# A change to a kernel

A Trainium2 kernel in raw Bass. Each change is traced through the code before it is run; then its result is given, and at the end why.

## The inputs

From the reference program:

~~~python
D_MODEL = 1024
BATCH = 1
SEQ = 256
DEPTH = 1
N_DIFF_HEADS = 4
DIFF_HEAD_DIM = 64
DIFF_V_DIM = 2 * DIFF_HEAD_DIM
DIFF_WIDTH = N_DIFF_HEADS * DIFF_V_DIM
N_MLSTM_HEADS = 4
MLSTM_QK_DIM = 64
MLSTM_V_DIM = 128
MLSTM_WIDTH = N_MLSTM_HEADS * MLSTM_V_DIM
MIX_WIDTH = DIFF_WIDTH + MLSTM_WIDTH
CONV_WIDTH = 4
CHUNK = 64
Q_BLOCK = 128
D_FF = 4 * D_MODEL
ROPE_THETA = 10000.0
EPS = 1e-6
IN_SIZES = (
    N_DIFF_HEADS * 2 * DIFF_HEAD_DIM,
    N_DIFF_HEADS * 2 * DIFF_HEAD_DIM,
    DIFF_WIDTH,
    N_MLSTM_HEADS * MLSTM_QK_DIM,
    N_MLSTM_HEADS * MLSTM_QK_DIM,
    MLSTM_WIDTH,
    MLSTM_WIDTH,
    N_MLSTM_HEADS,
    N_MLSTM_HEADS,
)
IN_WIDTH = sum(IN_SIZES)
IN_OFFSETS = tuple(int(o) for o in np.cumsum(IN_SIZES)[:-1])
CONV_CH = 2 * N_MLSTM_HEADS * MLSTM_QK_DIM
DEPTH_2 = 2
N_HEADS = 16
HEAD_DIM = D_MODEL // N_HEADS
ROPE_DIM = HEAD_DIM // 4
ROPE_THETA_2 = 500000.0
ATTN_SCALE = HEAD_DIM ** -0.5
N_DIL = len(DILATED_PAIRS)
BAND_BLOCK = 128
def setup_inputs(seed=0):
    out = dict(first_inputs(seed))
    for name, value in second_inputs(seed + 1).items():
        if name != "x":
            out[name + "_2"] = value
    return out
def setup_inputs(seed=0):
    import zlib
    import numpy as np
    out = dict(_drawn_inputs(seed))
    spreads = {}
    factors = {'conv_b': 5.146,
     'b_igate': 8.0,
     'lambda_q2': 5.863,
     'lambda_k2': 8.0,
     'a_q_norm_2': 5.524,
     'a_k_norm_2': 6.022,
     'b_q_norm_2': 7.272,
     'b_k_norm_2': 7.165,
     'ffn_conv_b_2': 8.0,
     'lambda_q1': 8.0,
     'lambda_k1': 8.0}
    for name, (base, spread) in spreads.items():
        noise = np.random.default_rng([zlib.crc32(name.encode()), seed]).standard_normal(out[name].shape)
        drawn = base * np.exp(spread * noise) if base else spread * noise
        out[name] = __import__('jax').numpy.asarray(drawn.astype(out[name].dtype))
    for name, factor in factors.items():
        out[name] = (out[name] * factor).astype(out[name].dtype)
    return out
~~~

## The kernel

This version passes the check below. Parts that the changes do not touch are left out, as marked.

~~~python
from contextlib import ExitStack, contextmanager
import numpy as np
import concourse.bass as bass
import concourse.mybir as mybir
F32 = mybir.dt.float32
F32R = mybir.dt.float32r
ALU = mybir.AluOpType
ACT = mybir.ActivationFunctionType
AX = mybir.AxisListType
P = 128
S = 256
TOK = S // P
D = 1024
KT = D // P
HD = 64
# ... lines 16 to 21 left out
VD = 128
# ... lines 23 to 27 left out
ROT = 16
# ... lines 29 to 32 left out
HP = P // 2
# ... lines 34 to 37 left out
def constant_tables():
# ... lines 39 to 42 left out
    src = np.arange(P)
# ... lines 44 to 55 left out
    for qt in range(TOK):
        mask_a[:, qt, 0:S] = allowed(0, token_at[qt * P:(qt + 1) * P][:, None], token_at[None, :])
        for half in range(2):
            own = token_at[qt * P + half * HP:qt * P + (half + 1) * HP]
# ... lines 60 to 63 left out
    row, col = np.arange(P)[:, None], np.arange(P)[None, :]
# ... lines 65 to 69 left out
        both = np.stack([np.cos(ang), np.sin(ang)])
# ... lines 71 to 73 left out
        both = rope(500000.0, ROT, tokens).transpose(0, 2, 1, 3)
# ... lines 75 to 90 left out
class Plan:
    def __init__(self, stages):
        self.stage, tally, self.nq = {}, {}, 0
        for s in stages:
            s.base = dict(tally)
            s.q0 = self.nq
            per = dict(s.counts)
# ... lines 98 to 115 left out
    def at(self, s, key, k, i=0):
        per = s.per.get(key, 0) if s.trips > 1 else 0
        v = s.base.get(key, 0) + k
        return v if per == 0 else i * per + v
    def filled(self, s, name, i=0):
        bank, n = s.use[name]
        return self.at(s, ("bank", bank), n + 1, i)
    def free(self, s, name, i=0):
        bank, n = s.use[name]
# ... lines 125 to 130 left out
LS_BANKS, LO_BANKS = (3, 6, 7, 3), (4, 6, 7, 5)
# ... lines 132 to 137 left out
def norm_stage(name, banks, scale=None, **more):
    uses = [(f"h{j}", banks[j]) for j in range(4)] + ([("scale", scale)] if scale is not None else [])
    return Stage(name, uses=uses, counts={"hiT": 8, "mh": 4, "ms": 2, "rstd": 2, "ln_norm": 2, **more})
def fine_stage(name, banks, scale, **more):
    uses = [(f"h{k}", banks[k % 4]) for k in range(8)] + [("scale", scale)]
# ... lines 143 to 145 left out
def row_out_quarters():
    return [None] * 3 + ["r2"] + [None] * 3 + ["r3"]
def row_out_uses():
    return [("r0", 0), ("r2", 2), ("r1", 1), ("r3", 3)]
def attention_uses(n):
    out = []
# ... lines 152 to 167 stand in the diff
        uses=[("dq0", 0), ("dq1", 1), ("gate_t", 7), ("dk0", 2), ("dk1", 3)]
        + [("mqk0", 4), ("mqk1", 5), ("mqk2", 6), ("mqk3", 7)]
        + [("dv0", 0), ("dv1", 1), ("qt0", 6), ("qt1", 7), ("kt0", 6), ("kt1", 7)],
        quarters=[None] * 3 + ["dq1"] + [None] * 3 + ["dk1"] + up_quarters("mqk") + [None] * 3 + ["dv1"],
        counts={"gates": 5, "lnf": 2, "gate_w": 2, "rot": 4, "cv": 4, "conv": 4, "ecv": 1, "mqk": 2, "dve_step": 13,
                "act_step": 2})
    uses = [("mv0", 2), ("mv1", 3), ("gate_m", 0), ("mo0", 0), ("mo1", 1)]
    for u in range(2 * NH1):
        uses += [(f"sA{u}", 6), (f"sB{u}", 7), (f"p{u}", 4), (f"o{u}", 5)]
# ... lines 177 to 235 left out
def blocks_kernel(nc, ins, out, at_const, at_col, at_row):
    plan = make_plan()
    st = plan.stage
    at, filled, free = plan.at, plan.filled, plan.free
    with ExitStack() as ctx:
        def sb(name, shape, dt=F32):
            return ctx.enter_context(nc.sbuf_tensor(name, shape, dt))
        def sem(name):
            return ctx.enter_context(nc.semaphore(name))
        ps = ctx.enter_context(nc.psum_tensor("ps", [P, 8, 512], F32))
# ... lines 246 to 253 left out
        u32 = sb("u32", [P, 4 * S])
        u_hi = sb("u_hi", [P, 4 * S], F32R)
        u_lo = sb("u_lo", [P, 4 * S], F32R)
        hid = sb("hid", [P, 4, S])
        qT = sb("qT", [P, 12, S])
        oT_hi = sb("oT_hi", [P, KT, S], F32R)
        oT_lo = sb("oT_lo", [P, KT, S], F32R)
        kT = sb("kT", [P, 12, S])
        vv = sb("vv", [P, TOK, 1536])
        sm = sb("sm", [P, 2, 512])
        prob = sb("prob", [P, 3, 512])
        pts = sb("pts", [P, 2, 512])
# ... lines 266 to 272 stand in the diff
        small = sb("small", [P, 256])
        gt_in = sb("gt_in", [P, KT * 8])
        atok = sb("atok", [P, 3, TOK, 4])
        tabs = sb("tabs", [P, 8, TOK, 2, ROT])
        gq = sb("gq", [P, 8])
# ... lines 278 to 281 left out
        def col(name, j=None, n=1):
            a, w = at_col[name]
            return cols[:, a:a + w] if j is None else cols[:, a + j:a + j + n]
# ... lines 285 to 287 left out
        ident = const("ident")
        gm = xn[0:4, :, :].rearrange("p t (r s) -> p (t r) s", s=S)
        scaled = o_sb[:, 0, :].rearrange("p (f s) -> p f s", s=S)
        rbc = o_sb[:, 1, TOK * P:TOK * P + S]
        second = xn[:, 1, :].rearrange("p (f s) -> p f s", s=S)
        summed = xn[:, 0, :].rearrange("p (f s) -> p f s", s=S)
        rope_r = o_sb[:, 1, 512:512 + 64 * TOK].rearrange("p (c t d) -> p c t d", c=2, t=TOK)
# ... lines 295 to 305 stand in the diff
        cell = {}
        def stat(name, n=1):
            if name not in cell:
                cell[name] = (sum(m for _, m in cell.values()), n)
            a, m = cell[name]
            return small[:, a:a + m]
        mqkT = kT[:, 4:8, :]
        turned_keys = prob
# ... lines 314 to 318 left out
        def v_own(qt, half):
            a = 512 + half * 512
            return vv[:, qt, a:a + 512]
# ... lines 322 to 325 left out
        def vm(tok):
            return vv[:, tok, 512:512 + 4 * 132].rearrange("p (h c) -> p h c", c=132)
        full = [sem(f"full{b}") for b in range(8)]
        drained = [sem(f"drained{b}") for b in range(8)]
        loaded = [sem(f"loaded{q}") for q in range(SLOTS)]
        hi_done = [sem(f"hi_done{q}") for q in range(SLOTS)]
        lo_done = [sem(f"lo_done{q}") for q in range(SLOTS)]
        used = [sem(f"used{q}") for q in range(SLOTS)]
        s = {n: sem(n) for n in (
            "x_in00", "x_in01", "x_in10", "x_in11", "ident_in", "gain_in", "cols_in", "const_in", "const_late", "rows_in",
# ... lines 336 to 342 stand in the diff
            return drained[stg.use[name][0]], filled(stg, name, i)
        def is_free(stg, name, i=0):
            return drained[stg.use[name][0]], free(stg, name, i)
        def bank(stg, name):
            return stg.use[name][0]
        def was_read(stg, n, i):
            by = stg.released[n]
            if isinstance(by, str):
                return is_full(stg, by, i)
# ... lines 352 to 354 left out
        def after_sum(name, rows_):
            return [[is_drained(st[name], f"{rows_}{2 * t + h}") for h in range(2)] for t in range(TOK)]
# ... lines 357 to 380 left out
        def _(sp):
# ... lines 382 to 477 left out
            for hf in range(2):
                attention_weights(st[f"half_b{hf}"], hf, ins["b_w_qkv"][0], 1)
# ... lines 480 to 482 left out
            for b, (t, h) in enumerate(((0, 0), (0, 1), (1, 0), (1, 1))):
                sp.wait_ge(*is_drained(st["ffn_b_tail"], f"acc{2 * t + h}"))
                sp.dma_start(out[0, t * P:(t + 1) * P, h * 512:(h + 1) * 512],
                             x[:, t, h * 512:(h + 1) * 512]).then_inc(s["stored"], 16)
            sp.wait_ge(s["stored"], 64)
        def units_a(hf):
            mask = const("mask_a", "p (t c) -> p t c", dict(t=TOK))
            for pr in range(4):
# ... lines 491 to 514 stand in the diff
        MIX_STEPS = len(VALUE_TILES) + len(GATE_TILES)
        MIX_SPLIT = (2, 3, 5, 7, 9, 10)
        GATE_STEP, HEAD_STEP, FIRST_TURN = 4, 7, 12
        @block.tensor
        def _(pe):
# ... lines 520 to 527 left out
            def dense_rows(stg, i, n0, names, turned=None, tiles=range(KT), after=None, of=(aT_hi, aT_lo), ready=None,
                           each=None, tokens=range(TOK)):
                for k in tiles:
# ... lines 531 to 538 left out
                    if each:
                        pe.wait_ge(*is_drained(st[turned], f"h{k}"))
                    elif turned and kk == 0:
                        pe.wait_ge(*is_drained(st[turned], f"h{q}"))
                    wh, wl = (w[:, slot, kk * 512:(kk + 1) * 512] for w in (w_hi, w_lo))
                    for t in tokens:
                        o = ps[:, bank(stg, names[t]), :]
                        if k == 0:
                            pe.wait_ge(*is_free(stg, names[t], i))
# ... lines 548 to 559 left out
            def dense_cols(stg, i, n0, names, turned=None, after=None, order=BY_PAIRS, each=None, fold=False):
                for q, (pair, deep) in enumerate(order):
                    slot = await_weights(stg, n0 + q, i)
                    for kk in range(4):
# ... lines 564 to 568 left out
                        for f in (2 * pair, 2 * pair + 1):
                            c0 = kk * 2 * P + (f % 2) * P
# ... lines 571 to 670 left out
            def spread_scale(name):
                stg = st[name]
                pe.wait_ge(s["rstd"], at(stg, "rstd", 2))
                pe.wait_ge(*is_free(stg, "scale"))
# ... lines 675 to 678 left out
                last.then_inc(full[b], 1)
            def pick_scale(name):
                stg = st[name]
                pe.wait_ge(s["rstd"], at(stg, "rstd", 2))
                pe.wait_ge(*is_free(stg, "scale"))
# ... lines 684 to 689 left out
                last.then_inc(full[b], 1)
            def scores(stg, un, u):
                banks = [bank(stg, f"s{h}{u}") for h in "AB"]
                for h in "AB":
                    pe.wait_ge(*is_free(stg, f"s{h}{u}"))
                for c, W, g, qt in un["scores"]:
                    for half in range(2):
                        q0 = half * HP
                        for h in range(2):
                            r = slice(h * HD, (h + 1) * HD)
                            last = pe.matmul(ps[q0:q0 + HP, banks[h], c:c + W],
                                             qT[r, g, qt * P + q0:qt * P + q0 + HP],
                                             kT[r, g, 0:W], start=True, stop=True)
                            if half and not un["own"] and c:
                                last.then_inc(full[banks[h]], 1)
                for j, g in enumerate(un["own"]):
                    for half in range(2):
                        q0 = un["queries"][0] * P + half * HP
                        own = slice(q0, q0 + HP)
                        for h in range(2):
                            r = slice(h * HD, (h + 1) * HD)
                            last = pe.matmul(ps[half * HP:(half + 1) * HP, banks[h], S + j * HP:S + (j + 1) * HP],
# ... lines 712 to 777 stand in the diff
                    b = bank(stg, names[h])
                    pe.wait_ge(*is_free(stg, names[h], i))
                    for j in range(2):
                        for t in range(TOK):
                            last = pe.transpose(ps[:, b, j * S + t * P:j * S + (t + 1) * P],
                                                src[:, t, (2 * h + j) * P:(2 * h + j + 1) * P], ident)
                    last.then_inc(full[b], 1)
# ... lines 785 to 787 left out
            pe.wait_ge(s["zeroed"], 1)
            spin(6, ps[:, 3, 0:P], hid[:, 0, 0:P])
            pe.wait_ge(s["ident_in"], 16)
# ... lines 791 to 800 left out
            pe.wait_ge(s["gate_w"], at(S_, "gate_w", 2))
            pe.wait_ge(*is_free(S_, "gate_t"))
# ... lines 803 to 808 left out
            last.then_inc(full[7], 1)
# ... lines 810 to 819 left out
            for u in range(MIX_STEPS):
# ... lines 821 to 823 left out
                if u < n:
                    pr, qt, W = units[u]["head"], units[u]["tok"], units[u]["W"]
                    for c in "AB":
                        pe.wait_ge(*is_free(S_, f"s{c}{u}"))
                    for half in range(2):
                        q0 = half * HP
# ... lines 830 to 855 left out
                    for t in range(units[v]["tiles"]):
# ... lines 857 to 1057 left out
        def _(act):
# ... lines 1059 to 1074 left out
            def turned(stg, gain, ks=range(KT)):
# ... lines 1076 to 1082 left out
            def turned_fine(stg, gain, ks):
                for k in ks:
                    act.wait_ge(*is_full(stg, f"h{k}"))
                    o = ps[:, bank(stg, f"h{k}"), (k // 4) * S:(k // 4 + 1) * S]
                    act.activation(aT_hi[:, k, :], o, ACT.Copy, scale=gain[:, k:k + 1]).then_inc(s["hiT"], 1)
# ... lines 1088 to 1098 left out
            def keep_scale(stg):
                act.wait_ge(*is_full(stg, "scale"))
                b = bank(stg, "scale")
                act.activation(rbc[:], ps[:, b, 0:S], ACT.Copy).then_inc(drained[b], 1)
            def post_square(out_stage, rows_, t, h):
                n = 2 * t + h
                act.wait_ge(*is_full(out_stage, f"{rows_}{n}"))
# ... lines 1106 to 1113 left out
            def first_split(slot):
                act.wait_ge(loaded[slot], 16)
                act.activation(w_hi[:, slot, :], w_in[:, slot, :], ACT.Copy).then_inc(hi_done[slot], 1)
            def exps(stg, un, u):
                for h in range(2):
                    act.wait_ge(*is_drained(stg, f"s{'AB'[h]}{u}"))
                    for i, (c, W, _) in enumerate(un["rows"]):
                        sc = score_ring[u % 3][:, h, c:c + W]
                        last = act.activation(sc, sc, ACT.Exp, scale=-1.0,
                                              bias=stat(f"nmax{u % 2}", 4)[:, 2 * i + h:2 * i + h + 1],
                                              accum_out=stat(f"den{u % 2}", 4)[:, 2 * i + h:2 * i + h + 1])
# ... lines 1125 to 1151 stand in the diff
                src = ps[:, b, :] if src is None else src
                act.activation(dst, src, ACT.Copy, scale=scale).then_inc(drained[b], 1)
            def evac_q(stg, name, i, j0, scale):
                act.wait_ge(*is_full(stg, name, i))
                b = bank(stg, name)
                v = ps[:, b, :].rearrange("p (j s) -> p j s", j=2)
                last = act.activation(qT[:, j0:j0 + 2, :], v, ACT.Copy, scale=scale)
                last.then_inc(drained[b], 1)
            def evac_k(stg, name, i, j0, scale):
                act.wait_ge(*is_full(stg, name, i))
                b = bank(stg, name)
                act.activation(kT[:, j0:j0 + 2, :], ps[:, b, :].rearrange("p (j s) -> p j s", j=2), ACT.Copy,
                               scale=scale).then_inc(drained[b], 1)
            act.dma_start(consts[:, 0:P], ins["consts"][:, 0:P]).then_inc(s["ident_in"], 16)
            act.dma_start(col("g_mix"), ins["cols"][:, 0:KT]).then_inc(s["gain_in"], 16)
            act.dma_start(cols[:, KT:], ins["cols"][:, KT:]).then_inc(s["cols_in"], 16)
# ... lines 1168 to 1172 left out
            act.activation(w_hi[:, 0, 0:512], w_in[:, 0, 0:512], ACT.Copy).then_inc(s["first_hi"], 1)
            act.wait_ge(loaded[0], 16)
            act.activation(w_hi[:, 0, 512:QW], w_in[:, 0, 512:QW], ACT.Copy).then_inc(hi_done[0], 1)
# ... lines 1176 to 1245 left out
            for u in range(MIX_STEPS):
# ... lines 1247 to 1260 left out
                if 2 <= u < n + 2:
# ... lines 1262 to 1265 left out
                    W = units[v]["tiles"] * P
                    act.activation(pts[:, v % 2, 0:W], ps[:, 4, 0:W], ACT.Copy).then_inc(drained[4], 1)
                if u < n:
# ... lines 1269 to 1271 left out
                    W = units[u]["W"]
# ... lines 1273 to 1378 left out
            def project_heads(S_, i, groups, layer, units):
# ... lines 1380 to 1403 left out
                for g in range(groups):
                    q0 = g * 12
# ... lines 1406 to 1431 left out
            def ffn(tag, layer):
                W = 2 * S
                cw = col(f"cw2{tag}").rearrange("p (j c) -> p j c", c=16)
                def halves(stg, i, names, fs):
# ... lines 1436 to 1555 left out
            for hf in range(2):
                S_ = st[f"half_b{hf}"]
                chain.enter(S_, 0)
                units = list(units_b(hf))
# ... lines 1560 to 1564 left out
        @block.gpsimd
        def _(pool):
            pool.memset(hid[:, 0, :], 0.0).then_inc(s["zeroed"], 1)
            pool.memset(gt_hi.bitcast(F32), 0.0)
            pool.memset(gt_lo.bitcast(F32), 0.0).then_inc(s["zeroed"], 1)
# ... lines 1570 to 1599 stand in the diff
                    pool.wait_ge(*is_drained(stg, names[f], i))
                    pool.wait_ge(s["conv"], at(stg, "conv", 4 * (n - 2) + f + 1, i))
                    pool.tensor_tensor(scaled[:, f, :], summed[:, f, :], rbc[:], ALU.mult).then_inc(s["scaled"], 1)
            def scale_ffn(tag):
                S_ = st[f"ffn_{tag}_head"]
                pool.wait_ge(*is_drained(st[f"norm_ffn_{tag}"], "scale"))
                scale_up(S_, 0, A4, 1)
                scale_up(S_, 0, B4, 2)
                S_ = st[f"ffn_{tag}_loop"]
# ... lines 1609 to 1619 stand in the diff
            chain = Chain(dve, "dve_step")
            link = chain.link
            def split(stg, n, i=0):
                if stg.q0 + n + SLOTS >= plan.nq:
                    return
                slot = plan.slot(stg, n)
                dve.wait_ge(hi_done[slot], plan.turn(stg, n, i, SLOTS) + 1)
                dve.tensor_tensor(w_lo[:, slot, :], w_in[:, slot, :], w_hi[:, slot, :].bitcast(F32),
                                  ALU.subtract).then_inc(lo_done[slot], 1)
# ... lines 1629 to 1631 left out
            def turned(stg, gain, ks=range(KT)):
                for k in ks:
# ... lines 1634 to 1640 left out
                    if k % 2 == 1:
                        ins_.then_inc(drained[b], 1)
            LOW, HIGH = range(KT // 2), range(KT // 2, KT)
            def turned_fine(stg, gain, ks):
                for k in ks:
                    dve.wait_ge(s["hiT"], at(stg, "hiT", k + 1))
                    b = bank(stg, f"h{k}")
                    dve.scalar_tensor_tensor(out=aT_lo[:, k, :], in0=ps[:, b, (k // 4) * S:(k // 4 + 1) * S],
                                             scalar=gain[:, k:k + 1], in1=aT_hi[:, k, :].bitcast(F32), op0=ALU.mult,
                                             op1=ALU.subtract).then_inc(drained[b], 1)
            def norm_mean(stg, t, squares):
                dve.wait_ge(s["mh"], at(stg, "mh", squares))
                m = stat("mh", 4)
                dve.tensor_tensor(stat("ms", 2)[:, t:t + 1], m[:, 2 * t:2 * t + 1], m[:, 2 * t + 1:2 * t + 2],
                                  ALU.add).then_inc(s["ms"], 1)
            def token_scale(stg, src):
                dve.tensor_copy(stat("rtok", 2), src)
                dve.tensor_scalar(stat("rtok8", 2), src, HD ** -0.5, None, ALU.mult).then_inc(s["rtok"], 1)
                dve.wait_ge(s["rtok"], at(stg, "rtok", 1))
            def post_keep(out_stage, rows_, gain, t, h):
                b = 2 * t + h
                sl = slice(h * 512, (h + 1) * 512)
                dve.wait_ge(s["msq"], at(st["post_mix" if out_stage is st["out1"] else "post_mlp"], "msq", b + 1))
                dve.tensor_tensor(xn[:, t, sl], ps[:, b, :], gain[:, sl], ALU.mult).then_inc(drained[b], 1)
            def post_mean(stg, t):
                m = stat("msq", 4)
                dve.wait_ge(s["msq"], at(stg, "msq", 2 * t + 2))
                dve.tensor_tensor(stat("pms", 2)[:, t:t + 1], m[:, 2 * t:2 * t + 1], m[:, 2 * t + 1:2 * t + 2],
                                  ALU.add).then_inc(s["pms"], 1)
            def post_add(stg, out_stage, rows_, t, hs=range(2)):
                dve.wait_ge(s["prstd"], at(stg, "prstd", t + 1))
                for h in hs:
                    sl = slice(h * 512, (h + 1) * 512)
                    dve.wait_ge(*is_drained(out_stage, f"{rows_}{2 * t + h}"))
                    dve.scalar_tensor_tensor(out=x[:, t, sl], in0=xn[:, t, sl], scalar=stat("prstd", 2)[:, t:t + 1],
                                             in1=x[:, t, sl], op0=ALU.mult, op1=ALU.add).then_inc(s["x_new"], 1)
            def sum_half(out_stage, rows_, t, h):
                b = 2 * t + h
                sl = slice(h * 512, (h + 1) * 512)
                dve.wait_ge(*is_full(out_stage, f"{rows_}{b}"))
                dve.tensor_tensor(x[:, t, sl], ps[:, b, :], x[:, t, sl], ALU.add).then_inc(drained[b], 1)
            def first_split(slot):
                dve.wait_ge(hi_done[slot], 1)
                dve.tensor_tensor(w_lo[:, slot, :], w_in[:, slot, :], w_hi[:, slot, :].bitcast(F32),
                                  ALU.subtract).then_inc(lo_done[slot], 1)
            def maxima(stg, un, u):
                if u >= 3:
                    dve.wait_ge(*is_full(stg, f"pB{u - 3}"))
                for h in range(2):
                    b = bank(stg, f"s{'AB'[h]}{u}")
                    dve.wait_ge(*is_full(stg, f"s{'AB'[h]}{u}"))
                    for i, (c, W, mask) in enumerate(un["rows"]):
                        dve.sem_inc(s["unit"], 1)
                        last = dve.tensor_tensor_reduce(
# ... lines 1695 to 1729 stand in the diff
                j = un["tok"] * 8 + un["head"]
                if v >= 2:
                    dve.wait_ge(s["oms"], at(st["mix"], "oms", v - 1))
                dve.tensor_tensor_reduce(out=rt[:, v % 2, :], in0=o, in1=o, scale=1.0 / VD, scalar=0.0, op0=ALU.mult,
                                         op1=ALU.add, accum_out=stat("oms", 16)[:, j:j + 1]).then_inc(s["oms"], 1)
# ... lines 1735 to 1738 left out
            turned(nrm, col("g_mix"), range(2))
            dve.wait_ge(s["first_hi"], 1)
            dve.tensor_tensor(w_lo[:, 0, 0:512], w_in[:, 0, 0:512], w_hi[:, 0, 0:512].bitcast(F32),
                              ALU.subtract).then_inc(s["first_lo"], 1)
            dve.wait_ge(hi_done[0], 1)
            dve.tensor_tensor(w_lo[:, 0, 512:QW], w_in[:, 0, 512:QW], w_hi[:, 0, 512:QW].bitcast(F32),
                              ALU.subtract).then_inc(lo_done[0], 1)
# ... lines 1746 to 1754 left out
            dve.wait_ge(s["gate_w"], 1)
            dve.tensor_tensor(gt_parts[1], gt_read, gt_parts[0].bitcast(F32), ALU.subtract).then_inc(s["gate_w"], 1)
# ... lines 1757 to 1760 left out
            dve.tensor_scalar(stat("nrstd", 2), stat("rstd", 2), -1.0, None, ALU.mult).then_inc(s["rtok"], 1)
            dve.wait_ge(s["rows_in"], 16)
            lam = row("lambda").rearrange("p (v d) -> p v d", v=4)
# ... lines 1764 to 1854 left out
            def head_scale(g):
                dve.wait_ge(*is_full(S_, f"lo{g}"))
                den = ps[:, LO_BANKS[g], :].rearrange("p (t c) -> p t c", t=2)[:, :, VD:VD + 1]
# ... lines 1858 to 1887 left out
            for u in range(MIX_STEPS):
                if 1 <= u <= n:
                    v = u - 1
                    W = units[v]["W"]
# ... lines 1892 to 1899 left out
                if u < n:
                    W = units[u]["W"]
# ... lines 1902 to 1905 left out
                        dve.sem_inc(s["unit"], 1)
# ... lines 1907 to 2018 left out
            def project_heads(S_, i, groups, layer, units):
# ... lines 2020 to 2028 left out
                def rotated_heads(names, j):
                    dve.wait_ge(s["rs8"], at(S_, "rs8", n[0] // 2, i))
                    for t in range(TOK):
# ... lines 2032 to 2040 left out
                        r1, r2 = (rt[:, c, :].rearrange("p (h d) -> p h d", d=ROT) for c in range(2))
# ... lines 2042 to 2046 left out
                for g in range(groups):
                    q0 = g * 12
# ... lines 2049 to 2072 left out
            def ffn(tag):
                W = 2 * S
# ... lines 2075 to 2229 left out
def lay_out(inputs):
# ... lines 2231 to 2234 left out
    unit = {n: np.asarray(v) for n, v in inputs.items()}
# ... lines 2236 to 2265 left out
    return packed, at_col, np.ascontiguousarray(np.concatenate(list(rows.values()))[None], dtype=np.float32), at_row
# ... lines 2267 to 2286 left out
~~~

## The check

Each version is built for the chip and then run in the instruction-level simulator with its race detector on. The run must end, and the outputs must be finite and agree with the reference within bounds. A version can fail by a data race, a semaphore race, a deadlock, NaN or inf, wrong values, a read of memory that it has not written, or a refusal by the build. The simulator fills memory that was never written with NaN and refuses most reads of bytes that still belong to an earlier tile. The race detector takes semaphore waits and drains, with what follows from them, as order. Queue order serves between TensorE's matmuls and transposes, except in the row-tile case below; on another engine it does not order a compute instruction's write after an earlier compute instruction's read, whatever the distance. It also counts as data races, when nothing orders them, two engines on one PSUM bank and 32-partition quadrant, reads included; two matmuls from different row tiles of one tiling mode into one bank and quadrant; and two Pool instructions in which different Q7 cores both read or both write the same 16 partitions, the cores being counted from each operand's start partition. A wait on an engine's compute instruction covers its earlier compute instructions. Most reads of SBUF or PSUM bytes last written under another tensor's name are refused, padding included.

## Change 1, to the kernel above

~~~diff
--- before.py
+++ after.py
@@ -152,16 +152,16 @@
     for u in range(n):
         out += [(f"sA{u}", 2 * (u % 2)), (f"sB{u}", 2 * (u % 2) + 1), (f"pA{u}", 4), (f"pB{u}", 5)]
         if u % 2:
-            out.append((f"o{u // 2}", 6 + u // 2 % 2))
+            out += [(f"oX{u // 2}", 6), (f"oY{u // 2}", 7)]
     return out
 def joined_uses(half):
     out = []
     for u in range(4):
         a, b = ((0, 1), (2, 3))[u % 2] if half == 0 else ((0, 2), (1, 3))[u % 2]
-        out += [(f"sA{u}", a), (f"sB{u}", b), (f"pA{u}", 4), (f"pB{u}", 5), (f"o{u}", 6 + u % 2)]
+        out += [(f"sA{u}", a), (f"sB{u}", b), (f"pA{u}", 4), (f"pB{u}", 5), (f"oX{u}", 6), (f"oY{u}", 7)]
     return out
-JOINED_COUNTS = {"prob": 8, "rd": 4, "rdb": 4, "bc": 4, "ohi": 4, "olo": 4}
-ATTENTION_COUNTS = {"prob": 16, "rd": 8, "rdb": 8, "bc": 4, "ohi": 4, "olo": 4}
+JOINED_COUNTS = {"prob": 8, "rd": 4, "diag": 4, "crossed": 4, "ohi": 8}
+ATTENTION_COUNTS = {"prob": 16, "rd": 8, "diag": 8, "crossed": 4, "ohi": 8}
 def make_plan():
     in1 = Stage(
         "in1",
@@ -266,7 +266,8 @@
         xq = sb("xq", [P, TOK, 512])
         sqb = sb("sqb", [P, TOK, 512])
         rt = sb("rt", [P, 2, P])
-        rden_wide = sb("rden_wide", [P, 3, S])
+        diag = sb("diag", [P, 3, S])
+        ident_pair = sb("ident_pair", [P, HP])
         consts = sb("consts", [P, sum(n for _, n in at_const.values())])
         cols = sb("cols", [P, sum(n for _, n in at_col.values())])
         rows = sb("rows", [P, sum(n for _, n in at_row.values())])
@@ -295,11 +296,11 @@
         pdf = qT[:, 8:11, :]
         gi = qT[0:4, 11, :]
         score_ring = (sm[:], xq[:], sqb[:])
-        turned_ring = (prob[:, 0:2, :], pts[:])
+        turned_at = (prob[:].rearrange("p a c -> p (a c)")[:, 0:768], prob[:].rearrange("p a c -> p (a c)")[:, 768:1536],
+                     pts[:].rearrange("p a c -> p (a c)")[:, 0:768], hid[:].rearrange("p a c -> p (a c)")[:, 0:768])
+        turned_ring = [b_.rearrange("p (r c) -> p r c", r=2) for b_ in turned_at]
         pdf = qT[:, 8:11, :]
         gi = qT[0:4, 11, :]
-        sums_over = [hid[:, j, :] for j in range(2)]
-        headed = [hid[:, 2 + j, :] for j in range(2)]
         gt_hi, gt_lo = (o_[:, 0:2, :].rearrange("p a s -> p (a s)") for o_ in (oT_hi, oT_lo))
         gt_parts = [g_.rearrange("p (k g c) -> p k g c", g=2, c=32)[:, :, :, 0:4] for g_ in (gt_hi, gt_lo)]
         gt_read = gt_in[:].rearrange("p (k g c) -> p k g c", g=2, c=4)
@@ -336,7 +337,7 @@
             "rows_late", "gate_in", "first_in", "first_hi", "first_lo", "stored", "ln_norm", "ln_post", "hiT", "mh", "ms", "rstd", "rtok", "conv", "act_step", "dve_step",
             "gates", "lnf", "rot", "cv", "ecv", "mqk", "prob", "pd", "oms", "wm",
             "orstd", "osq", "hms", "dm", "ovar", "sig", "sq", "ms8", "rs8", "silu", "u", "uhi", "ulo", "msq", "pms", "prstd", "x_new",
-            "half", "scaled", "r2", "lam", "zeroed", "const_ready", "gate_w", "unit", "rd", "rdb", "bc", "ohi", "olo")}
+            "half", "scaled", "r2", "lam", "zeroed", "const_ready", "gate_w", "unit", "rd", "diag", "pair", "crossed", "ohi")}
         def is_full(stg, name, i=0):
             return full[stg.use[name][0]], filled(stg, name, i)
         def is_drained(stg, name, i=0):
@@ -491,24 +492,32 @@
                 for qt in range(TOK):
                     yield dict(k=hf * 4 + pr, residues=True, per=2, at=pr * P, own=(pr, 4 + pr),
                                scores=[(0, S, 8 + pr, qt)], rows=[(0, S + P, mask[:, qt, :])], queries=[qt],
-                               values=[(0, pr * P, 0, P), (1, pr * P, 0, P)], turned=[0, P])
+                               scaled=(0, 0, 0))
         def units_b(hf):
             mask = const("causal")
             for pr in range(4):
                 yield dict(k=hf * 4 + pr, residues=False, per=1, own=(),
                            scores=[(0, P, pr, 0), (P, S, pr, 1)],
                            rows=[(0, P, mask[:, P:2 * P]), (P, S, mask)], queries=[0, 1],
-                           values=[(0, pr * P, 0, S), (1, pr * P, P, P)], turned=[0, S])
+                           at=pr * P, scaled=(0, 1, 1))
         def units_diff():
             for pr in range(NH1):
                 for qt in range(TOK):
                     yield dict(tok=qt, head=pr, W=(qt + 1) * P, tiles=qt + 1,
                                values=[(t, vv[:, t, pr * P:(pr + 1) * P]) for t in range(qt + 1)])
-        def heads_to(a, un):
+        def heads_to(a, un, z):
             v = a[:, un["k"], :]
-            return v.rearrange("p (c s r) -> p r s c", s=4, r=4) if un["residues"] else v
-        def heads_from(a, un):
-            return a.rearrange("p (r s c) -> p r s c", s=4, c=16) if un["residues"] else a
+            if un["residues"]:
+                return v.rearrange("p (c s r) -> p r s c", s=4, r=4)[:, 2 * z:2 * z + 2, :, :]
+            return v.rearrange("p (t h c) -> p h t c", t=TOK, h=2)[:, z, :, :]
+        def heads_from(b, un):
+            v = ps[:, b, 0:P]
+            return v.rearrange("p (r s c) -> p r s c", s=4, c=16) if un["residues"] else \
+                v.rearrange("p (t c) -> p t c", t=TOK)
+        def values_at(u, units):
+            per = units[0]["per"]
+            j = u // per - 2
+            return j if u % per == 0 and 0 <= j < len(units) // per else None
         VALUE_TILES = ((0, 1), (2,), (3,), (4, 5), (6,), (7,))
         GATE_TILES = tuple(((k, (0, 1)),) for k in range(4)) + \
             tuple(((k, (t,)), (k + 1, (t,))) for t in range(TOK) for k in (4, 6))
@@ -712,66 +721,77 @@
                                              qT[r, g, own], kT[r, g, own], start=True, stop=True)
                             if (j, half) == (1, 1):
                                 last.then_inc(full[banks[h]], 1)
-            def turn_unit(stg, v):
+            def turn_unit(stg, un, v):
+                banks = [bank(stg, f"p{r}{v}") for r in "AB"]
+                for r in "AB":
+                    pe.wait_ge(*is_free(stg, f"p{r}{v}"))
+                pe.wait_ge(s["diag"], at(stg, "diag", v + 1))
                 for h in range(2):
-                    b = bank(stg, f"p{'AB'[h]}{v}")
-                    pe.wait_ge(*is_free(stg, f"p{'AB'[h]}{v}"))
-                    pe.wait_ge(s["prob"], at(stg, "prob", 2 * v + h + 1))
                     for t in range(3):
-                        last = pe.transpose(ps[:, b, t * P:(t + 1) * P],
-                                            score_ring[v % 3][:, h, t * P:(t + 1) * P], ident)
-                    last.then_inc(full[b], 1)
-            def turn_sums(stg, un, v, b):
-                pe.wait_ge(s["rdb"], at(stg, "rdb", v + 1))
-                for j, qt in enumerate(un["queries"]):
-                    pe.transpose(ps[:, b, S + qt * P:S + (qt + 1) * P], rden_wide[:, v % 3, j * P:(j + 1) * P], ident)
-                for h in "AB":
-                    pe.wait_ge(*is_drained(stg, f"p{h}{v}"))
-            def own_values(un, v, b):
-                turned, qt = turned_ring[v % 2], un["queries"][0]
-                for half in range(2):
-                    q = half * HP
-                    for h in range(2):
-                        c = un["at"] + h * HD
-                        last = pe.matmul(ps[h * HD:(h + 1) * HD, b, qt * P + q:qt * P + q + HP],
-                                         v_own(qt, half)[:, c:c + HD], turned[:, h, S + q:S + q + HP],
-                                         start=False, stop=(half == 1))
-                return last
-            def unit_values(un, v, b):
-                turned = turned_ring[v % 2]
-                q0, n = un["queries"][0] * P, len(un["values"])
-                for m, (t, c, at_, W) in enumerate(un["values"]):
-                    for h in range(2):
-                        last = pe.matmul(ps[h * HD:(h + 1) * HD, b, q0 + at_:q0 + at_ + W],
-                                         vv[:, t, c + h * HD:c + (h + 1) * HD],
-                                         turned[:, h, un["turned"][m]:un["turned"][m] + W],
-                                         start=(m == 0), stop=(m == n - 1 and not un["own"]))
-                return own_values(un, v, b) if un["own"] else last
+                        d0 = (2 * un["scaled"][t] + h) * HP
+                        for r in range(2):
+                            rows_ = slice(r * HP, (r + 1) * HP)
+                            for c in range(2):
+                                c0 = t * P + c * HP
+                                last = pe.matmul(ps[c * HP:(c + 1) * HP, banks[r], (3 * h + t) * HP:(3 * h + t + 1) * HP],
+                                                 score_ring[v % 3][rows_, h, c0:c0 + HP],
+                                                 diag[rows_, v % 3, d0:d0 + HP], start=True, stop=True)
+                            if (h, t) == (1, 2):
+                                last.then_inc(full[banks[r]], 1)
+            def value_items(units, j, z, r, h):
+                un = units[units[0]["per"] * j]
+                rows_ = slice(r * HP, (r + 1) * HP)
+                c = slice(un["at"] + h * HD, un["at"] + (h + 1) * HD)
+                t0 = 3 * h * HP
+                if un["per"] == 1:
+                    turned = turned_ring[j % 4]
+                    return [(vv[rows_, 0, c], turned[rows_, z, t0:t0 + P], slice(0, P)),
+                            (vv[rows_, 1, c], turned[rows_, z, t0 + P:t0 + P + HP], slice(HP, P))]
+                v = 2 * j + z
+                turned, qt = turned_ring[v % 4], units[v]["queries"][0]
+                return [(vv[rows_, t, c], turned[rows_, :, t0 + t * HP:t0 + (t + 1) * HP], slice(0, P)) for t in range(TOK)] + \
+                    [(v_own(qt, q)[rows_, c], turned[rows_, q, t0 + P:t0 + P + HP], slice(q * HP, (q + 1) * HP))
+                     for q in range(2)]
+            def values(stg, units, j, part):
+                banks = [bank(stg, f"o{z}{j}") for z in "XY"]
+                if part == 1:
+                    pe.wait_ge(s["crossed"], at(stg, "crossed", j + 1))
+                if part == 0:
+                    for z in "XY":
+                        pe.wait_ge(*is_free(stg, f"o{z}{j}"))
+                    for r in "AB":
+                        pe.wait_ge(*is_drained(stg, f"p{r}{units[0]['per'] * (j + 1) - 1}"))
+                items = {(r, h): value_items(units, j, r ^ part, r, h) for r in range(2) for h in range(2)}
+                n = len(items[0, 0])
+                for m in range(n):
+                    for r in range(2):
+                        for h in range(2):
+                            w, src, cols_ = items[r, h][m]
+                            last = pe.matmul(ps[h * HD:(h + 1) * HD, banks[r ^ part], cols_], w, src,
+                                             start=(part == 0 and m == 0), stop=(part == 1 and m == n - 1))
+                        if part == 1 and m == n - 1:
+                            last.then_inc(full[banks[r ^ part]], 1)
+                if part == 0:
+                    last.then_inc(s["crossed"], 1)
             def attention(stg, units, v_names, behind):
-                n = len(units)
-                for u in range(1, n + 2):
+                n, per = len(units), units[0]["per"]
+                for u in range(1, n + per + 1):
                     if u + 1 < n:
                         scores(stg, units[u + 1], u + 1)
-                    if u <= n:
-                        turn_unit(stg, u - 1)
-                    if u >= 2:
-                        v = u - 2
-                        un = units[v]
-                        j, i = divmod(v, un["per"])
-                        b = bank(stg, f"o{j}")
-                        if i == 0:
-                            pe.wait_ge(*is_free(stg, f"o{j}"))
-                        turn_sums(stg, un, v, b)
-                        if v == 0:
+                    j = values_at(u, units)
+                    if j is not None:
+                        if j == 0:
                             for nm in v_names:
                                 pe.wait_ge(*is_drained(stg, nm))
-                        last = unit_values(un, v, b)
-                        if i == un["per"] - 1:
-                            last.then_inc(full[b], 1)
+                        values(stg, units, j, 0)
+                    if u <= n:
+                        turn_unit(stg, units[u - 1], u - 1)
+                    if j is not None:
+                        values(stg, units, j, 1)
                     if u in behind:
                         behind[u]()
             def heads_ready(halves):
-                return [(s["olo"], at(halves[k // 4], "olo", k % 4 + 1)) for k in range(KT)]
+                return [is_drained(halves[k // 4], f"oY{k % 4}") for k in range(KT)]
             def turn_heads(stg, names, i, n_rot, src=xq):
                 pe.wait_ge(s["rot"], at(stg, "rot", n_rot, i))
                 for h in range(2):
@@ -1125,27 +1145,23 @@
                     last.then_inc(s["prob"], 1)
             def attention(stg, units, last):
                 n, per = len(units), units[0]["per"]
-                for u in range(1, n + 4):
+                for u in range(1, n + per + 1):
                     if u <= n:
                         v = u - 1
                         b = bank(stg, f"pA{v}")
                         act.wait_ge(*is_full(stg, f"pA{v}"))
-                        act.activation(turned_ring[v % 2][:, 0, 0:3 * P], ps[:, b, 0:3 * P], ACT.Copy)\
-                            .then_inc(drained[b], 1)
+                        act.activation(turned_ring[v % 4][:, 0, :], ps[:, b, 0:3 * P], ACT.Copy).then_inc(drained[b], 1)
                     if u == n - 1:
                         split(stg, last)
+                    j = values_at(u, units)
+                    if j is not None:
+                        for z in range(2):
+                            un, name = units[per * j], f"o{'XY'[z]}{j}"
+                            act.wait_ge(*is_full(stg, name))
+                            act.activation(heads_to(oT_hi, un, z), heads_from(bank(stg, name), un), ACT.Copy)\
+                                .then_inc(s["ohi"], 1)
                     if u + 1 < n:
                         exps(stg, units[u + 1], u + 1)
-                    j, i = divmod(u - 1 - per, per)
-                    if i == 0 and 0 <= j < n // per:
-                        act.wait_ge(*is_full(stg, f"o{j}"))
-                        act.activation(sums_over[j % 2], ps[:, bank(stg, f"o{j}"), S:2 * S], ACT.Copy)\
-                            .then_inc(s["bc"], 1)
-                    j, i = divmod(u - 2 - per, per)
-                    if i == 0 and 0 <= j < n // per:
-                        act.wait_ge(*is_drained(stg, f"o{j}"))
-                        act.activation(heads_to(oT_hi, units[per * j]), heads_from(headed[j % 2], units[per * j]),
-                                       ACT.Copy).then_inc(s["ohi"], 1)
             def evac_v(stg, name, i, dst, scale, src=None):
                 act.wait_ge(*is_full(stg, name, i))
                 b = bank(stg, name)
@@ -1570,30 +1586,14 @@
             for t in range(TOK):
                 last = pool.memset(vm(t)[:, :, VD:VD + 1], 1.0)
             last.then_inc(s["const_ready"], 1)
+            pool.wait_ge(s["ident_in"], 16)
+            pool.tensor_tensor(ident_pair[:], ident[:, 0:HP], ident[:, HP:P], ALU.add).then_inc(s["pair"], 1)
             S_ = st["in1"]
             pool.wait_ge(s["ecv"], at(S_, "ecv", 1))
             for j in range(2):
                 pool.tensor_tensor(mqkT[:, 2 * j:2 * j + 2, :].rearrange("p a b -> p (a b)"),
                                    hid[:, 2 * j:2 * j + 2, :].rearrange("p a b -> p (a b)"),
                                    u32[:, j * 512:(j + 1) * 512], ALU.mult).then_inc(s["mqk"], 1)
-            def low_part(stg, units, j):
-                un = units[units[0]["per"] * j]
-                pool.wait_ge(s["ohi"], at(stg, "ohi", j + 1))
-                pool.tensor_tensor(heads_to(oT_lo, un), heads_from(headed[j % 2], un),
-                                   heads_to(oT_hi, un).bitcast(F32), ALU.subtract).then_inc(s["olo"], 1)
-            def wide_parts(stg, units):
-                n, per = len(units), units[0]["per"]
-                for v in range(n):
-                    m = 2 * len(units[v]["queries"])
-                    pool.wait_ge(s["rd"], at(stg, "rd", v + 1))
-                    pool.tensor_copy(rden_wide[:, v % 3, 0:m * HD].rearrange("p (h d) -> p h d", d=HD),
-                                     stat(f"rden{v % 3}", 4)[:, 0:m].unsqueeze(2).broadcast_to([P, m, HD]))\
-                        .then_inc(s["rdb"], 1)
-                    j, i = divmod(v - 2 - per, per)
-                    if i == 0 and j >= 0:
-                        low_part(stg, units, j)
-                for j in range((n - 3) // per, n // per - 1):
-                    low_part(stg, units, j)
             A4, B4 = [f"a{f}" for f in range(4)], [f"b{f}" for f in range(4)]
             def scale_up(stg, i, names, n):
                 for f in range(4):
@@ -1609,11 +1609,7 @@
                 with trips(pool, S_) as i:
                     scale_up(S_, i, A4, 1)
                     scale_up(S_, i, B4, 2)
-            for hf in range(2):
-                wide_parts(st[f"half_a{hf}"], list(units_a(hf)))
             scale_ffn("a")
-            for hf in range(2):
-                wide_parts(st[f"half_b{hf}"], list(units_b(hf)))
             scale_ffn("b")
         @block.vector
         def _(dve):
@@ -1695,35 +1691,39 @@
                             out=score_ring[u % 3][:, h, c:c + W], in0=ps[:, b, c:c + W], in1=mask, scale=1.0, scalar=BIG,
                             op0=ALU.add, op1=ALU.min, accum_out=stat(f"nmax{u % 2}", 4)[:, 2 * i + h:2 * i + h + 1])
                     last.then_inc(drained[b], 1)
+            def scales(stg, un, v):
+                m = 2 * len(un["queries"])
+                rden = stat(f"rden{v % 3}", 4)[:, 0:m]
+                dve.wait_ge(s["prob"], at(stg, "prob", 2 * v + 2))
+                dve.reciprocal(rden, stat(f"den{v % 2}", 4)[:, 0:m]).then_inc(s["rd"], 1)
+                dve.wait_ge(s["rd"], at(stg, "rd", v + 1))
+                dve.tensor_tensor(diag[:, v % 3, 0:m * HP].rearrange("p (m c) -> p m c", c=HP),
+                                  ident_pair[:].unsqueeze(1).broadcast_to([P, m, HP]),
+                                  rden.unsqueeze(2).broadcast_to([P, m, HP]), ALU.mult).then_inc(s["diag"], 1)
             def attention(stg, units, last):
                 n, per = len(units), units[0]["per"]
-                for u in range(1, n + 3):
+                dve.wait_ge(s["pair"], 1)
+                scales(stg, units[0], 0)
+                for u in range(1, n + per + 1):
+                    if u + 1 < n:
+                        maxima(stg, units[u + 1], u + 1)
                     if u <= n:
                         v = u - 1
-                        m = 2 * len(units[v]["queries"])
                         b = bank(stg, f"pB{v}")
-                        dve.wait_ge(s["prob"], at(stg, "prob", 2 * v + 2))
-                        dve.reciprocal(stat(f"rden{v % 3}", 4)[:, 0:m], stat(f"den{v % 2}", 4)[:, 0:m])\
-                            .then_inc(s["rd"], 1)
-                        if u + 1 < n:
-                            maxima(stg, units[u + 1], u + 1)
                         dve.wait_ge(*is_full(stg, f"pB{v}"))
-                        dve.tensor_copy(turned_ring[v % 2][:, 1, 0:3 * P], ps[:, b, 0:3 * P]).then_inc(drained[b], 1)
+                        dve.tensor_copy(turned_ring[v % 4][:, 1, :], ps[:, b, 0:3 * P]).then_inc(drained[b], 1)
+                    if u < n:
+                        scales(stg, units[u], u)
                     if u == n - 1:
                         split(stg, last)
-                    j, i = divmod(u - 1 - per, per)
-                    if i == 0 and 0 <= j < n // per:
-                        b = bank(stg, f"o{j}")
-                        dve.wait_ge(s["bc"], at(stg, "bc", j + 1))
-                        if j >= 2:
-                            dve.wait_ge(s["olo"], at(stg, "olo", j - 1))
-                        dve.tensor_tensor(headed[j % 2], ps[:, b, 0:S], sums_over[j % 2], ALU.mult)\
-                            .then_inc(drained[b], 1)
-                un = units[n - per]
-                dve.wait_ge(s["ohi"], at(stg, "ohi", n // per))
-                dve.wait_ge(s["olo"], at(stg, "olo", n // per - 1))
-                dve.tensor_tensor(heads_to(oT_lo, un), heads_from(headed[(n // per - 1) % 2], un),
-                                  heads_to(oT_hi, un).bitcast(F32), ALU.subtract).then_inc(s["olo"], 1)
+                    j = values_at(u, units)
+                    if j is not None:
+                        for z in range(2):
+                            un, name = units[per * j], f"o{'XY'[z]}{j}"
+                            b = bank(stg, name)
+                            dve.wait_ge(s["ohi"], at(stg, "ohi", 2 * j + z + 1))
+                            dve.tensor_tensor(heads_to(oT_lo, un, z), heads_from(b, un),
+                                              heads_to(oT_hi, un, z).bitcast(F32), ALU.subtract).then_inc(drained[b], 1)
             def sum_square(un, v):
                 dve.wait_ge(*is_drained(st["mix"], f"o{v}"))
                 o = o_sb[:, un["tok"], un["head"] * P:(un["head"] + 1) * P]
~~~

### Trace

1. Hunks in order.
- Uses: `o{j}` becomes `oX{j}` (bank 6) and `oY{j}` (bank 7). Counts gain `diag` and `crossed`, `ohi` becomes 8, and `rdb`, `bc`, `olo` go.
- `rden_wide` becomes `diag` [P,3,S]; `ident_pair` [P,64] is new.
- `turned_ring` becomes four [P,2,384] views: prob 0:768, prob 768:1536, pts 0:768, hid 0:768. `sums_over` and `headed` go.
- Semaphores `diag`, `pair`, `crossed` are added.
- - Units gain `scaled`, and `units_b` also `at`; `heads_to` is split by z and `heads_from` reads one bank's 0:P; `values_at` is new.
- PE: transposes become 64×64 matmuls against `diag`; `values` runs in parts 0 and 1; `heads_ready` waits on `oY`.
- ACT: copies pA into the ring, and oX/oY into `oT_hi`.
- Pool: builds `ident_pair`; `wide_parts` and `low_part` go.
- DVE: new `scales`; `oT_lo` is computed straight from PSUM.

2. Counts. For half_a, n=8, per=2, u=1..10, and `values_at` gives j=0..3 at u=4,6,8,10. For half_b, n=4, per=1, u=1..5, and j=0..3 at u=2..5. `crossed` gets 4 and `ohi` 2×4=8 in both. `scales` runs for unit 0 and then u=1..n-1, so `rd` and `diag` get 8 and 4. All match the constants.

3. Row tiles in `turn_unit`. r=0 (partitions 0–63) writes bank 4 and r=1 writes bank 5, so the row tiles are on separate banks. Columns are (3h+t)·64, up to 384, exactly what ACT and DVE read as `0:3 * P`. The largest d0 is (2+1)·64=192, inside S=256. For half_a d0 ≤ 64, inside m·HP=128, which `scales` writes. Both `full` increments come after all writes, and the Trainium skill ("PSUM — Partial Sum Buffer") states that matmuls complete in program order.

4. Row tiles in `values`. Part 0 sends r=0 to bank 6 and r=1 to bank 7; part 1 swaps them. Does the swap collide? Part 1 waits `crossed` ≥ j+1, incremented by part 0's last matmul, so the crossing is ordered. Part 0 of j+1 waits `is_free` on both banks, which follows `full` from part 1. `start` sits on m=0 of part 0, once per bank and h, covering columns 0:128 on disjoint partition halves. Later writes accumulate. In part 0 `then_inc(full)` is skipped, so no matmul carries more than one increment.

5. Values. For z=r^part, bank z receives both key halves r. In half_a, turned[:, rq] holds the queries of half rq, so `turned[rows_, :, t0+t*HP...]` gives 128 queries of tile qt=z, matching residues 2z:2z+2. In half_b, columns t0:t0+128 hold (t=0,t=1), which are query tiles 0 and 1 against key tile 0. The third block is query tile 1 against key tile 1, into columns 64:128. `scaled=(0,1,1)` selects den column 2i+h for these. The layout agrees with `heads_to`.

6. Score ring reuse. `maxima(u)` waits full pB{u-3}, which follows PE's reads of that slot. `diag[v%3]` was read by turn_unit(v-3), and DVE waited full pB{v-1} before `scales(v)`. `rden{v%3}` was last read by the diag op of v-3, covered through that same pB wait, since turn_unit waited `diag`.

7. `nmax` reuse. `maxima(u+1)` overwrites nmax{(u+1)%2}, read by exps(u-1). `scales(u-1)`, in the previous trip or before the loop, waited `prob` ≥ 2u. Ordered.

8. `den` reuse. ACT's exps(u+1) overwrites den{(u+1)%2}, read by the reciprocal in `scales(u-1)`. exps waits drained s{u+1}, from `maxima(u+1)`, issued after `scales(u-1)` on DVE, and a wait on a later instruction covers earlier ones. That closes it.

9. Turned ring, half_a. ACT at u writes slot (u-1)%4, last used by unit v-4. At u=5, v=4 rewrites slot 0. Units 0 and 1 are read by values j=0 at PE's u=4, parts 0 and 1, before turn_unit(4) at u=5. The copy waits full pA4, which covers both parts. v=5 at u=6 is later still. At PE's u=4, turn_unit(3) fills slot 3 while part 1 reads slots 0 and 1: disjoint. In half_b, values j runs at u=j+2 and waits drained pA/pB{j}; four units fill four slots once. Part 1 inherits part 0's waits through PE order.

10. Deadlock check, half_b, u=2. PE runs scores(3), values(0,0), turn_unit(1), values(0,1). scores(3) needs s1 drained by maxima(1), assumed issued in the unprinted prologue as before. values(0,0) needs pA0/pB0 drained, done at u=1. turn_unit(1) needs `diag` ≥ 2, from DVE at u=1, which needs exps(1), also in the unprinted prologue. DVE at u=2 does maxima(3), waits pB1, then scales(2) waits exps(2), issued by ACT at the end of u=1. DVE then waits `ohi`, and ACT at u=2 needs oX0 full, which PE supplies. Those waits resolve. In `joined_uses` the order of uses per bank is unchanged for banks 4/5 and monotone for banks 6/7.

11. Banks 6 and 7 read by two engines. DVE waits `ohi` ≥ 2j+z+1, so its read of bank z follows ACT's. ACT reads oY while DVE reads oX, on different banks. PE part 1: `full` of bank 7 comes on r=0's last matmul and bank 6 on r=1's last, each after all writes to its bank. `heads_ready` waits drained oY, which covers DVE's oX write and, through `ohi`, both ACT writes.

12. Semaphore races. `ohi`, `rd`, `diag` and `crossed` each have one incrementing engine; the former mixed `olo` is gone. `drained[6]` and `drained[7]` are incremented once per use. Both Pool and PE wait `ident_in` ≥ 16, from one DMA.

13. Pool neighbours. `ident_pair` comes between the memsets of `vm` and the `mqkT` products. All operands of the new op start at partition 0, so each Q7 core stays on its own 16 partitions. `ident[:, 0:HP] + ident[:, HP:P]` gives a 64-identity on each half, reads consts after the wait, and DVE waits `pair`.

14. New writes into hid and prob. Slot 3 is hid[:, 0:3], first written at u=4 after full pA3 and pB3. The old code wrote `sums_over` in hid at u=3 (half_a) or u=2 (half_b), so earlier readers in the FFN lie far behind through the norm and projection stages. Slot 1 now covers prob[:, 2]. `turned_keys = prob` is used in omitted code. Whether and when the next half's projection writes `turned_keys` or hid, through `behind` or `project_heads`, relative to values reading slots 0, 1 and 3, is decided in lines left out.

15. Legality. Matmul operands are fp32 SBUF with equal start partitions, 0 or 64, and outputs start at 0 or 64. The moving operand [64,2,64] has 128 elements against a 128-column output. The DVE subtract takes one PSUM input. SBUF grows by 256 bytes per partition; the semaphore count falls by three and rises by three.

16. Weighing. No printed line shows a fault. The riskiest new access is part 1 of `values`, writing a bank from the other row tile, closed by `pe.wait_ge(s["crossed"], at(stg, "crossed", j + 1))`. The residual risk is a race on prob or hid with omitted projection code, or a mismatch with the unprinted prologue. The forecast is a pass.

Verdict before the run: it passes the check (chance of passing: 66 in 100).

### Result

The version passed the check. It also gave the right result on a Trainium2 chip.

## Why change 1 passed

A near version failed with a data race:

~~~text
PsumBankConflict: PSUM bank conflict (core 0): PE WRITE(ps) and the earlier PE WRITE(ps) both use PSUM bank 7, partitions 0-31, and nothing orders them: the earlier instruction is PE instruction #2474 and engine PE is only synchronized with PE instructions through #2447. PSUM collision: two Tensor Engine matmuls from different row tiles (stationary operands at SBUF partitions 64 and 0, tiling mode 64x64) write the same PSUM bank quadrant (partitions 0-63 and 0-63) without ordering. The PE array runs different row tiles of one tiling mode concurrently; on trn2 this is NRT error 1004 (PSUM_COLLISION) at 4 or more fp32 columns per matmul and silently wrong sums at 1-2 columns.
[cut]
~~~

From that version to this one (the hunks that bear on the fault; 2 others are left out):

~~~diff
--- before.py
+++ after.py
@@ -755,4 +755,6 @@
             def values(stg, units, j, part):
                 banks = [bank(stg, f"o{z}{j}") for z in "XY"]
+                if part == 1:
+                    pe.wait_ge(s["crossed"], at(stg, "crossed", j + 1))
                 if part == 0:
                     for z in "XY":
@@ -770,11 +772,6 @@
                         if part == 1 and m == n - 1:
                             last.then_inc(full[banks[r ^ part]], 1)
-            def between(stg, v):
-                banks = [bank(stg, f"p{r}{v}") for r in "AB"]
-                for r in range(2):
-                    rows_ = slice(r * HP, (r + 1) * HP)
-                    for c in range(2):
-                        pe.matmul(ps[c * HP:(c + 1) * HP, banks[r], 0:HP], ident_pair[rows_, :], ident_pair[rows_, :],
-                                  start=True, stop=True)
+                if part == 0:
+                    last.then_inc(s["crossed"], 1)
             def attention(stg, units, v_names, behind):
                 n, per = len(units), units[0]["per"]
@@ -790,6 +787,4 @@
                     if u <= n:
                         turn_unit(stg, units[u - 1], u - 1)
-                    elif j is not None:
-                        between(stg, n - 1)
                     if j is not None:
                         values(stg, units, j, 1)
~~~

The riskiest place is `values`, where banks 6 and 7 each take matmuls from both row tiles. By `banks[r ^ part]`, part 0 writes bank 7 from partitions 64–127, and part 1 opens by writing bank 7 from partitions 0–63.

The check and the message require an order stronger than queue order for two row tiles of one tiling mode on one bank and quadrant. The Trainium skill ("PSUM — Partial Sum Buffer") agrees and leaves that synchronization to software. The order comes from `last.then_inc(s["crossed"], 1)` on part 0's last matmul and `pe.wait_ge(s["crossed"], at(stg, "crossed", j + 1))` before part 1. One increment suffices, since that page has matmuls complete in program order. The swap back at j+1 waits `is_free` on both banks.

The near version had neither line. Only `turn_unit`, or the filler matmuls of `between`, stood between the parts, and these give distance without a wait on part 0. The message names bank 7, partitions 0-31, stationary operands at partitions 64 and 0, and PE synchronized only through #2447 while the earlier write is #2474. The pair is likely a part 0 matmul with r=1, h=0 and part 1's first matmul with r=0, h=0. Whether the spacing would have sufficed on a chip: not run.

The trace in hindsight. Step 4 decided it: it found the row-tile swap on banks 6 and 7 and closed it with the `crossed` wait.

Step 3, "Both `full` increments come after all writes": bank 4's increment is followed by two matmuls into bank 5; each does follow every write to its own bank. Step 9, "turn_unit(3) fills slot 3": it writes banks 4 and 5, and the ACT and DVE copies fill the slot. Neither affects the result.

Step 10 assumed maxima(1) and exps(1) in the left-out prologue, and step 14 left the reuse of prob and hid to left-out lines. The pass settles both for the check: no deadlock and no race were reported.

To carry over. When a change sends matmuls from different row tiles of one tiling mode into the same PSUM bank and quadrant, list the bank per row tile for each pass and look, at every swap, for a wait or an explicit drain covering the earlier tile's last matmul. Matmuls issued in between give no order that the check accepts.
